# A change to a kernel

A Trainium2 kernel in Tile. Each change is traced through the code before it is run; then its result is given, and at the end why.

## The inputs

From the reference program:

~~~python
D_MODEL = 1024
BATCH = 1
SEQ = 512
DEPTH = 1
PLE_DIM = 256
D_FF = 2816
N_HEADS = 8
N_KV_HEADS = 2
HEAD_DIM = 64
HEADS_PER_GROUP = N_HEADS // N_KV_HEADS
NSA_WIDTH = N_HEADS * HEAD_DIM
KV_WIDTH = N_KV_HEADS * HEAD_DIM
S5_WIDTH = D_MODEL - NSA_WIDTH
S5_GROUP = 16
S5_GROUPS = S5_WIDTH // S5_GROUP
S5_STATE = 64
CMP_LEN = 32
CMP_STRIDE = 16
CMP_HIDDEN = 256
SEL_BLOCK = 64
SEL_TOPK = 16
WINDOW = 512
Q_BLOCK = 128
ROPE_THETA = 10000.0
RMS_EPS = 1e-6
NEG = -1e30
BIG = 1e9
IN_COLS = NSA_WIDTH + 6 * KV_WIDTH + 3 * N_HEADS + S5_WIDTH
kernel_name = "hybrid_nsa_s5_macaron_block"
~~~

The reference program's inputs, by name, type and shape:

~~~text
x: float32 [1, 512, 1024]
p: float32 [1, 1, 512, 256]
norm_ffn1: float32 [1, 1024]
ffn1_w1: float32 [1, 1024, 2816]
ffn1_w3: float32 [1, 1024, 2816]
ffn1_w2: float32 [1, 2816, 1024]
norm_mix: float32 [1, 1024]
w_in: float32 [1, 1024, 1816]
cmp_pe_k: float32 [1, 32, 64]
cmp_pe_v: float32 [1, 32, 64]
cmp_wk1: float32 [1, 2048, 256]
cmp_wk2: float32 [1, 256, 64]
cmp_wv1: float32 [1, 2048, 256]
cmp_wv2: float32 [1, 256, 64]
s5_a_re: float32 [1, 32, 64]
s5_a_im: float32 [1, 32, 64]
s5_log_dt: float32 [1, 32]
s5_b_re: float32 [1, 32, 64, 16]
s5_b_im: float32 [1, 32, 64, 16]
s5_c_re: float32 [1, 32, 16, 64]
s5_c_im: float32 [1, 32, 16, 64]
s5_d: float32 [1, 32, 16]
s5_w_glu: float32 [1, 512, 512]
s5_b_glu: float32 [1, 512]
w_out: float32 [1, 1024, 1024]
norm_ffn2: float32 [1, 1024]
ffn2_w1: float32 [1, 1024, 2816]
ffn2_w3: float32 [1, 1024, 2816]
ffn2_w2: float32 [1, 2816, 1024]
norm_ple: float32 [1, 1024]
w_ple_gate: float32 [1, 1024, 1024]
w_ple: float32 [1, 256, 1024]
norm_final: float32 [1024]
~~~

## The kernel

This version passes the check below. Parts that the changes do not touch are left out, as marked.

~~~python
import math
from contextlib import ExitStack, nullcontext
import numpy as np
import concourse.bass as bass
import concourse.tile as tile
from concourse import mybir
from concourse._compat import with_exitstack
F32 = mybir.dt.float32
FR = mybir.dt.float32r
BF = mybir.dt.bfloat16
I32 = mybir.dt.int32
AF = mybir.ActivationFunctionType
OP = mybir.AluOpType
AX = mybir.AxisListType
D_MODEL = 1024
SEQ = 512
PLE_DIM = 256
D_FF = 2816
KT = D_MODEL // 128
FT_N = D_FF // 128
CHUNKS = [range(0, 6), range(6, 12), range(12, 17), range(17, 22)]
UNIT = 1024
NEG = -1e30
MAGIC = 12582912.0
LOG2E = 1.4426950408889634
NG = 32
GC = 4
NCH = NG // GC
def _ffn_order():
    order = []
    for c, fl in enumerate(CHUNKS):
        order.append(("up", fl[0]))
        if c:
            order.append(("down", c - 1))
        order.extend(("up", f) for f in fl[1:])
    order.append(("down", len(CHUNKS) - 1))
    return order
FFN_ORDER = _ffn_order()
def _unit_widths():
    w = []
    def ffn():
        for kind, i in FFN_ORDER:
            w.extend([UNIT, UNIT] if kind == "up" else [UNIT] * len(CHUNKS[i]))
    ffn()
    w.extend([UNIT] * 12)
    w.extend([840, 840, 560])
    w.extend([UNIT] * 8)
    w.extend([UNIT] * 2)
    w.extend([UNIT] * 8)
    w.extend([UNIT] * 2)
    ffn()
    w.extend([UNIT] * 8)
    return w
UNIT_W = _unit_widths()
UNIT_OFF = np.concatenate([[0], np.cumsum(UNIT_W)]).tolist()
@with_exitstack
def block_kernel(ctx: ExitStack, tc: tile.TileContext, a: dict, out: bass.AP):
    nc = tc.nc
    V, S, G, PE = nc.vector, nc.scalar, nc.gpsimd, nc.tensor
    PS = bass.MemoryType.PSUM
    pers = ctx.enter_context(tc.tile_pool(name="pers", bufs=1, side="right"))
    ring = ctx.enter_context(tc.tile_pool(name="ring", bufs=1, side="right"))
    psum = ctx.enter_context(tc.tile_pool(name="psum", bufs=2, space=PS))
    dram = ctx.enter_context(tc.tile_pool(name="dram", bufs=1, space=bass.MemoryType.DRAM))
    def pad(pool, n):
        if n:
            pool.tile([128, n // 4], F32, name="pad", bufs=1)
    def bank(tag, shape=(128, 512), dt=F32):
        return psum.tile(list(shape), dt, tag=tag, name="ps_" + tag)
    h = pers.tile([128, KT, SEQ], F32, name="h")
    pad(pers, PADS[0])
    xv = a["xT"].rearrange("(k p) t -> p k t", p=128)
    gains = pers.tile([128, 4, KT], F32, name="gains")
    raws, loads = {}, {}
    def load_unit(i, q, parts=None):
        w = UNIT_W[i]
        raw = ring.tile([128, UNIT], F32, tag="raw", name="raw", bufs=4)
        src = a["wpack"][128 * UNIT_OFF[i]:128 * UNIT_OFF[i + 1]]
        raws[i] = raw
        if parts is None:
            loads[i] = q.dma_start(raw[:, :w], src.rearrange("(p c) -> p c", c=w))
            return None
        src = src.rearrange("(n p c) -> n p c", p=128, n=len(parts))
        return [lambda c=c, i=i: q.dma_start(raw[:, c], src[i]) for i, c in enumerate(parts)]
    PARTS = [slice(i * 256, i * 256 + 256) for i in range(UNIT // 256)]
    w0, w1 = (load_unit(i, nc.sync, PARTS) for i in range(2))
    nc.scalar.dma_start(gains, a["gains"])
    for k in range(KT):
        if k % 2 == 0:
            w0[k // 2]()
        nc.sync.dma_start(h[:, k, :], xv[:, k, :])
        if k % 2 == 0:
            w1[k // 2]()
    load_unit(2, nc.sync)
    load_unit(3, nc.sync)
    ident = pers.tile([128, 128], F32, name="ident")
    nc.sync.dma_start(ident, a["ident"])
    identb = pers.tile([128, 128], BF, name="identb")
    G.tensor_copy(identb, ident)
    onesr = pers.tile([128, 128], FR, name="ones")
    ones = onesr.bitcast(F32)
    G.memset(ones, 1.0)
    pinned = tc.keep_in_program_order
    def mm(o, lhsT, rhs, start, stop, **kw):
        return PE.matmul(o, lhsT, rhs, start=start, stop=stop, **kw)
    unit_i = [0]
    wz = ring.tile([128, UNIT], FR, tag="hi", name="wz", bufs=3)[:, :SEQ // 2].bitcast(BF)
    V.memset(wz, 0.0)
    cold = bank("D")
    for i in range(COLD):
        pinned(mm(cold, wz[:, :128], wz, True, True))
    def unit(raw_only=False, keep=None, q=nc.scalar, after=None, at=None):
        i = unit_i[0] if at is None else at
        if at is None:
            unit_i[0] += 1
        w = UNIT_W[i]
        if i not in raws:
            load_unit(i, q)
        raw = raws.pop(i)
        if raw_only:
            return raw
        return split(raw, (slice(0, w),), keep, after)
    def free(i):
        return i
    def split_parts(raw, parts, keep=None, after=None, kept=free):
        pool, n = (keep, 5) if keep else (ring, 3)
        hi = pool.tile([128, UNIT], FR, tag="hi", name="hi", bufs=n)
        lo = pool.tile([128, UNIT], FR, tag="lo", name="lo", bufs=n)
        for c in parts:
            p, q = S.copy(hi[:, c], raw[:, c]), None
            with tc.issue_after(after.ins) if after else nullcontext():
                q = V.tensor_tensor(lo[:, c], raw[:, c], hi[:, c].bitcast(F32), OP.subtract)
            kept(p), kept(q)
            yield hi, lo
    def split(raw, parts=(slice(0, UNIT),), keep=None, after=None, kept=free):
        return list(split_parts(raw, parts, keep, after, kept))[-1]
    def mm3(o, wh, wl, xh, xl, first, last, kept=free):
        kept(mm(o, wh, xh, first, False))
        kept(mm(o, wh, xl, False, False))
        kept(mm(o, wl, xh, False, last))
    xpool = ctx.enter_context(tc.tile_pool(name="xpool", bufs=1))
    npool = ctx.enter_context(tc.tile_pool(name="npool", bufs=1, side="right"))
    class Norm:
        def __init__(self, gi, pool):
            self.gi = gi
            self.xh = pool.tile([128, KT, SEQ], FR, tag="xh", name="xh")
            self.xl = pool.tile([128, KT, SEQ], FR, tag="xl", name="xl")
            self.acc = npool.tile([128, SEQ], F32, tag="acc", name="acc", bufs=1)
        def split_k(self, k):
            g = gains[:, self.gi, k:k + 1]
            p = self.scaled = S.activation(self.xh[:, k, :], h[:, k, :], AF.Copy, scale=g)
            self.last = V.scalar_tensor_tensor(self.xl[:, k, :], h[:, k, :], g, self.xh[:, k, :].bitcast(F32),
                                               OP.mult, OP.subtract)
            return p, self.last
        def square(self, k, adder, tmp=None):
            if k == 0:
                return S.activation(self.acc, h[:, k, :], AF.Square)
            else:
                sq = tmp(k) if tmp else npool.tile([128, SEQ], F32, tag="sq", name="sq", bufs=1)
                S.activation(sq, h[:, k, :], AF.Square)
                if k == 1 and self.gi in WIDE:
                    adder.scalar_tensor_tensor(self.acc, self.acc, D_MODEL / 128 * 1e-6, sq, OP.add, OP.add)
                else:
                    adder.tensor_tensor(self.acc, self.acc, sq, OP.add)
        def feed(self, k):
            self.split_k(k)
            self.square(k, V)
        def quarter(self, r, c):
            return [[x[:, 4 * r + k, 256 * c:256 * c + 256] for x in (self.xh, self.xl)] for k in range(4)]
        def finish(self, pin=False):
            ah, al, t = (npool.tile([128, SEQ], d, tag=g, name=n, bufs=1)
                         for g, n, d in (("dg", "ah", FR), ("sq", "al", FR), ("dg", "nw", F32)))
            y = self.rb = npool.tile([128, SEQ], F32, tag="rb", name="rb", bufs=1)
# ... lines 174 to 185 left out
    class Scaled(Norm):
        def __init__(self, gi, pool):
            self.gi = gi
            self.acc = npool.tile([128, SEQ], F32, tag="acc", name="acc", bufs=1)
        def feed(self, k):
            self.square(k, V)
        def spread(self, tmp, xpool, pool, pb):
            self.rb = pb
            self.xh, self.xl = (xpool.tile([128, KT, SEQ], FR, tag=n, name=n) for n in ("xh", "xl"))
            xs = [tmp() for _ in range(KT // 2)]
            def row(k):
                return xs[k // 2][:, k % 2]
            def scale(k):
                pinned(V.scalar_tensor_tensor(row(k), h[:, k, :], gains[:, self.gi, k:k + 1], pb, OP.mult, OP.mult))
                S.copy(self.xh[:, k], row(k))
# ... lines 201 to 206 left out
            def quarter(r, c, i):
                return xs[2 * r + i][:, :, 256 * c:256 * c + 256]
            def combine(n, a, b, op):
                t = tmp().rearrange("p a (b c) -> p (a b) c", c=256)
                with tc.issue_after(self.last.ins):
                    for i in range(2):
                        V.tensor_tensor(t[:, 2 * i:2 * i + 2], a(i), b(i), op)
                hi = pool.tile([128, 4, 256], FR, name=f"sh{n}")
                lo = pool.tile([128, 4, 256], FR, name=f"sl{n}")
                S.copy(hi, t)
                V.tensor_tensor(lo, t, hi.bitcast(F32), OP.subtract)
                return [(hi[:, k], lo[:, k]) for k in range(4)], lambda i: t[:, 2 * i:2 * i + 2]
# ... lines 219 to 224 left out
    def rsqrt_rows(parts, nb, pin=False, beside=None):
        steps = rsqrt_steps(parts, nb, pin, beside=beside)
        next(steps)
        return next(steps)
    def rsqrt_steps(parts, nb, pin=False, pin_last=False, beside=None):
# ... lines 230 to 235 left out
        ms, ri, t = (npool.tile([128, 4], F32, tag=n, name=n, bufs=2)[:, :nb] for n in ("ms", "ri", "nt"))
# ... lines 237 to 246 left out
        dg = npool.tile([128, 4, 128], FR if split_rows else F32, tag="dg", name="dg")[:, :nb]
        if split_rows:
            rh, rl = (npool.tile([128, 4], d, tag=n, name=n, bufs=1) for n, d in (("rh", FR), ("rl", F32)))
            dl = npool.tile([128, 4, 128], FR, tag="sq", name="dl", bufs=1)
# ... lines 251 to 270 left out
    def dump_h():
        for k in range(KT):
            nc.sync.dma_start(out.rearrange("(k p) t -> p k t", p=128)[:, k, :], h[:, k, :])
    negh = pers.tile([128, 4], F32, name="negh")
    G.memset(negh, -0.5)
    def ffn(nrm, done, pools, plain, bg=None, first=None):
        wait = next(bg) if bg else None
        fast = bg is None
        with ExitStack() as fctx:
            hp, fp, cp, xp = pools
            hid, ahead = {}, []
            def hidden(f, t3):
                hq = hp.tile([128, 2, SEQ], FR, tag="hq", name="hq")
                hh, hl = hq[:, 0], hq[:, 1]
                if fast or f >= plain:
                    S.copy(hh, t3)
                else:
                    V.tensor_copy(hh, t3)
                V.tensor_tensor(hl, t3, hh.bitcast(F32), OP.subtract)
                hid[f] = (hh, hl)
            def up_fast(f):
                r0 = unit(True).rearrange("p (b c) -> p b c", b=2)
                r1 = unit(True).rearrange("p (b c) -> p b c", b=2)
                u0 = split(r0.rearrange("p b c -> p (b c)"))
                s13 = cp.tile([128, 2, 512], F32, tag="s13", name="s13", bufs=1)
                V.tensor_tensor(s13, r0, r1[:, 0:1].to_broadcast([128, 2, 512]), OP.add)
                made = []
                u1 = split(s13.rearrange("p b c -> p (b c)"), kept=made.append)
                aa = xp.tile([128, 2, 512], FR, tag="aa", name="aa")
                ah, al = aa[:, 0], aa[:, 1]
                with tc.issue_after(made[0].ins):
                    S.copy(ah, r1[:, 1])
                V.tensor_tensor(al, r1[:, 1], ah.bitcast(F32), OP.subtract)
                s24 = cp.tile([128, 2, 512], F32, tag="s24", name="s24", bufs=1)
                V.tensor_tensor(s24[:, 0], s13[:, 1], r0[:, 0], OP.add)
                V.tensor_tensor(s24[:, 1], s24[:, 0], r1[:, 1], OP.add)
                made2 = []
                u2 = split(s24.rearrange("p b c -> p (b c)"), kept=made2.append)
                zx, zy, zz = bank("A"), bank("B"), bank("D")
                lo, hi = slice(0, 256), slice(256, 512)
                def product(o, w, half, x, first):
                    for k in range(4):
                        sl = slice(512 * half + k * 128, 512 * half + (k + 1) * 128)
                        for i, (a_, b_) in enumerate(((0, 0), (0, 1), (1, 0))):
                            mm(o, w[a_][:, sl], x[k][b_], first and k + i == 0, k == 3 and i == 2,
                               skip_group_check=True)
                def copied(n, o):
                    t = cp.tile([128, 256], F32, tag=n, name=n)
                    S.copy(t, o)
                    return t
                product(zx[:, lo], u0, 0, nrm.quarter(0, 0), True)
                p1 = copied("p1", zx[:, lo])
                product(zz[:, hi], u0, 1, nrm.t[3], True)
                p = {}
                def seventh():
                    product(zy[:, lo], u1, 0, nrm.t[2], True)
                    p[7] = copied("p7", zy[:, lo])
                def fifth():
                    product(zz[:, lo], u1, 1, nrm.t[0], False)
                    p[5] = copied("p5", zz[:, lo])
                for step in (fifth, seventh) if fast and f == plain else (seventh, fifth):
                    step()
                p7, p5 = p[7], p[5]
                product(zx[:, lo], (ah, al), 0, nrm.quarter(1, 0), False)
                product(zy[:, lo], u2, 0, nrm.t[1], False)
                product(zz[:, lo], u2, 1, nrm.quarter(1, 1), False)
                t1 = fp.tile([128, SEQ], F32, tag="t1", name="t1")
                t3 = fp.tile([128, SEQ], F32, tag="t3", name="t3")
                e = cp.tile([128, 256], F32, tag="e", name="e")
                with tc.issue_after(made2[0].ins):
                    S.activation(t1[:, lo], zx[:, lo], AF.Silu)
                V.tensor_tensor(e, zy[:, lo], p1, OP.subtract)
                V.tensor_tensor(t1[:, hi], p7, e, OP.subtract)
                V.tensor_tensor(t3[:, hi], e, p5, OP.subtract)
                V.tensor_tensor(t1[:, hi], t1[:, hi], zz[:, lo], OP.add)
                V.tensor_tensor(t3[:, lo], e, zz[:, hi], OP.add)
                S.activation(t1[:, hi], t1[:, hi], AF.Silu)
                V.tensor_tensor(t3, t1, t3, OP.mult)
                hidden(f, t3)
                paced(t3)
            def paced(t3):
                if bg and wait is not None:
                    state["step"] = pace.tile([128, 1], F32, tag="step", name="step", bufs=3)
                    V.tensor_copy(state["step"], t3[:, 0:1])
            def renorm(k):
                row = k, k + KT // 2
                xs = [fp.tile([128, SEQ], F32, tag=n, name="xr") for n in ("t1", "t3")]
                raw = ring.tile([128, 2, SEQ], F32, tag="raw", name="xraw", bufs=4)
                for i, k_ in enumerate(row):
                    nc.sync.dma_start(raw[:, i], xv[:, k_, :])
                for i, (k_, t) in enumerate(zip(row, xs)):
                    V.scalar_tensor_tensor(t, raw[:, i], gains[:, nrm.gi, k_:k_ + 1], nrm.rb, OP.mult, OP.mult)
                    S.copy(nrm.xh[:, k_, :], t)
                    V.tensor_tensor(nrm.xl[:, k_, :], t, nrm.xh[:, k_, :].bitcast(F32), OP.subtract)
                c = slice(0, 256), slice(256, 512)
                t = xp.tile([128, 4, 256], F32, tag="aa", name="xt")
                sums = [xp.tile([128, 4, 256], FR, name=f"{n}{k}") for n in ("sh", "sl")]
                for i in range(4):
                    nrm.t[i].append([x[:, i] for x in sums])
                V.tensor_tensor(t[:, 0], xs[0][:, c[0]], xs[0][:, c[1]], OP.subtract)
                V.tensor_tensor(t[:, 1], xs[1][:, c[1]], t[:, 0], OP.add)
# ... lines 372 to 375 left out
            def up_pair():
                w00, w01, w10 = (unit(after=a_) for a_ in (None, nrm.last, nrm.last))
                z = [[bank("A"), bank("B")] for _ in range(2)]
                def part(f, j, w, k, i):
                    sl = slice(k * 128, (k + 1) * 128)
                    x_ = (nrm.xh, nrm.xl, nrm.xh)[i]
                    pinned(mm(z[f][j], w[i // 2][:, sl], x_[:, k, :], k + i == 0, k == KT - 1 and i == 2))
                def row(fs, k):
                    for f, j, w, n in ((0, 0, w00, 3), (0, 1, w01, 2), (1, 0, w10, 2)):
                        for i in range(n if f in fs else 0):
                            part(f, j, w, k, i)
                for fs, k in [((0,), 0), ((0,), 1), ((1,), 0), ((1,), 1)] + [((0, 1), k) for k in range(2, KT)]:
                    row(fs, k)
                w11 = unit()
                for f, j, w in ((0, 1, w01), (1, 0, w10)):
                    for k in range(KT):
                        part(f, j, w, k, 2)
                gate(0, z[0])
                for k in range(KT):
                    for i in range(3):
                        part(1, 1, w11, k, i)
                gate(1, z[1])
            def gate(f, z):
                t1 = fp.tile([128, SEQ], F32, tag="t1", name="t1")
                t3 = fp.tile([128, SEQ], F32, tag="t3", name="t3")
                S.activation(t1, z[0], AF.Silu)
                V.tensor_tensor(t3, t1, z[1], OP.mult)
                hidden(f, t3)
                paced(t3)
            def up(f):
# ... lines 406 to 409 left out
                wu = first if f == 0 and first else [ahead.pop() if ahead else unit(), unit()]
                z = [bank("C"), bank("C")] if f == 2 else [bank("A"), bank("B")]
                both = [(j, k) for j in range(2) for k in range(KT)]
                if f == 0:
                    both = [(j, k) for k in range(KT) for j in range(2)]
                for j, k in both:
                    sl = slice(k * 128, (k + 1) * 128)
                    mm3(z[j], wu[j][0][:, sl], wu[j][1][:, sl], nrm.xh[:, k, :], nrm.xl[:, k, :],
                        k == 0, k == KT - 1, pinned if f == 0 and first else free)
                if f == 0:
                    ahead.append(split(unit(True), kept=pinned))
                    p = pinned(nrm.square(0, V))
                    with tc.issue_after(p.ins):
                        for k in range(1, KT):
                            nrm.square(k, V, lambda k: fp.tile([128, SEQ], F32, tag=("t1", "t3")[k % 2], name="sq"))
                if not hasattr(nrm, "rb"):
                    nrm.finish()
                    state["rb"] = nrm.copied.ins
                if f > RENORM:
                    return gate(f, z)
                t1 = fp.tile([128, SEQ], F32, tag="t1", name="t1")
                t3 = fp.tile([128, SEQ], F32, tag="t3", name="t3")
                V.tensor_tensor(t1, z[0], nrm.rb, OP.mult)
                S.activation(t1, t1, AF.Silu)
                V.tensor_tensor(t3, z[1], nrm.rb, OP.mult)
                V.tensor_tensor(t3, t1, t3, OP.mult)
                hidden(f, t3)
                paced(t3)
            def down(fl, last, between=None):
                n = len(fl)
                o = {}
                order = [(m, j) for m in range(KT) for j in range(n)]
                if last:
                    order = [(m, j) for m in range(2) for j in range(n - 1)] + [(m, n - 1) for m in range(2)]
                    order += [(m, j) for m in range(2, KT) for j in range(n)]
                us = {}
                for m, j in order:
                    if j == 0:
                        o[m] = bank("C")
                    i, q = divmod(m * n + j, 8)
                    if i not in us:
                        us[i] = unit()
                    sl = slice(q * 128, (q + 1) * 128)
                    mm3(o[m], us[i][0][:, sl], us[i][1][:, sl], *hid[fl[j]], j == 0, j == n - 1,
                        pinned if last and m < 2 else free)
                    if j < n - 1:
                        continue
                    V.scalar_tensor_tensor(h[:, m, :], o[m], 0.5, h[:, m, :], OP.mult, OP.add)
                    if last:
                        done(m)
                    if between and m % 2 == 0:
                        between(m // 2)
            for kind, i in FFN_ORDER:
                if kind == "up":
                    up(i)
                    for _ in range(4):
                        if wait is not None and i >= wait:
                            wait = next(bg, None)
                else:
                    if bg and i == 1:
                        xp, cp = xp(fctx)
                    down(CHUNKS[i], i == len(CHUNKS) - 1, renorm if bg and i == 1 else None)
    s5i = dram.tile([128, NG, 256], F32, tag="s5i", name="s5i")
    fd, cd, sd = (s5i[:, :, i:j] for i, j in ((0, 128), (128, 192), (192, 256)))
    s5o = dram.tile([128, NG, 256], F32, tag="s5o", name="s5o")
    md, gd = (s5o[:, :, i:j] for i, j in ((0, 128), (128, 256)))
    r8 = pers.tile([128, NG], F32, name="r8")
    def s5_constants(sp, late_pool):
        yield 3
        if True:
            def paced(by=None):
                seen = late_pool.tile([128, 1], F32, tag="seen", name="seen")
                return tc.issue_after(G.tensor_copy(seen, state["step"] if by is None else by).ins)
            def t32(name, n=1):
                return sp.tile([128, n, NG], F32, name=name) if n > 1 else sp.tile([128, NG], F32, name=name)
            def late(dst, src):
                with tc.issue_after(loads[7].ins):
                    nc.scalar.dma_start(dst, src)
            prm = t32("prm", 3)
            late(prm, a["s5_prm"])
            bx = sp.tile([128, 2, NG, 16], F32, tag="bx", name="bx")
            late(bx, a["s5_b"])
            cx = sp.tile([128, 2, NG, 16], F32, name="cx")
            late(cx, a["s5_c"])
            dk = sp.tile([16, NG], F32, name="dk")
            late(dk, a["s5_dT"])
            sgn = late_pool.tile([128, 2], F32, name="sgn")
# ... lines 497 to 499 left out
            def exp(dst, src, w):
                xc, kk, f, p = (sp.tile([128, w], F32, tag=f"ex{i}", name=f"ex{i}") for i in range(4))
                ii = sp.tile([128, w], I32, tag="exi", name="exi")
# ... lines 503 to 514 left out
            PI = (3.140625, 9.67502593994140625e-4, 1.50995798977e-7)
            def reduce_pi(x, k, ph, mult):
                V.tensor_scalar(k, ph, 1.0 / (mult * math.pi), MAGIC, OP.mult, OP.add)
                V.tensor_scalar(k, k, -MAGIC, None, OP.add)
                src = ph
                for c in PI:
                    V.scalar_tensor_tensor(x, k, -c * mult, src, OP.mult, OP.add)
                    src = x
# ... lines 523 to 533 left out
            J = 9
            ph, px, kk, z = t32("ph", J), t32("px", J), t32("pk", J), t32("pz", J)
            sn, cs = (late_pool.tile([128, J, NG], F32, name=n) for n in ("sn", "cs"))
# ... lines 537 to 594 left out
            dd = sp.tile([16, NG, 16], F32, name="dd")
            V.tensor_tensor(dd, ident[:16, None, :16].to_broadcast([16, NG, 16]),
                            dk[:, :, None].to_broadcast([16, NG, 16]), OP.mult)
            b2 = sp.tile([128, 2, NG, 16], F32, name="b2")
            bt = sp.tile([128, NG, 16], F32, tag="bt", name="bt")
            def bc(t):
                return t[:, :, None].to_broadcast([128, NG, 16])
# ... lines 602 to 610 left out
            zz = late_pool.tile([128, 1, 112], F32, tag="zz", name="zz")
# ... lines 612 to 616 left out
            ft = sp.tile([128, NG, 8, 16], F32, tag="big0", name="ft")
# ... lines 618 to 627 left out
            fs = late_pool.tile([128, NG, 128], F32, tag="big1", name="fs")
# ... lines 629 to 634 left out
            gt = sp.tile([128, NG, 9, 16], F32, tag="big0", name="gt")
            cp = sp.tile([128, NG, 16], F32, name="cp")
            ct = sp.tile([128, NG, 16], F32, tag="bt", name="ct")
# ... lines 638 to 650 left out
            kt = late_pool.tile([16, NG, 128], F32, tag="big1", name="kt")
# ... lines 652 to 666 left out
            tcs = late_pool.tile([128, 2, NG, 64], F32, tag="big1", name="tcs")
            tc_, ts_ = tcs[:, 0], tcs[:, 1]
            w1 = late_pool.tile([128, NG, 32], F32, tag="bx", name="w1")
# ... lines 670 to 673 left out
            for j in range(6):
# ... lines 675 to 680 left out
                dr, di = tc_[:, :, n:2 * n], ts_[:, :, n:2 * n]
                t = w1[:, :, 0:n]
                with paced():
                    G.tensor_tensor(t, si, bi, OP.mult)
# ... lines 685 to 693 left out
    pace = ctx.enter_context(tc.tile_pool(name="pace", bufs=1, side="right"))
    def feed_next(gi, pool=xpool, kind=Norm):
        def done(m):
            if m == 0:
                state["n"] = kind(gi, pool)
            state["n"].feed(m)
        return done
    n1 = Norm(0, xpool)
    steps = [split_parts(unit(True), PARTS, kept=pinned) for _ in range(2)]
    first = [None, None]
    for k in range(KT):
        if k % 2 == 0:
            first[0] = next(steps[0])
        for p in n1.split_k(k):
            pinned(p)
        if k % 2 == 0:
            first[1] = next(steps[1])
    with ExitStack() as f1:
        hp1 = f1.enter_context(tc.tile_pool(name="hid", bufs=7, reuse_waits="tile"))
        pad(pace, PADS[4])
        fp1 = f1.enter_context(tc.tile_pool(name="ffn", bufs=2, side="right", reuse_waits="tile"))
        s5d = f1.enter_context(tc.tile_pool(name="s5d", bufs=1, side="right", reuse_waits="tile"))
        s5c = ExitStack()
        sp = s5c.enter_context(tc.tile_pool(name="s5c", bufs=1, side="right", reuse_waits="tile"))
        def combos(fctx):
            s5c.close()
            n1.t = [], [], [], []
            pool = fctx.enter_context(tc.tile_pool(name="sums", bufs=1, reuse_waits="tile"))
            pad(pool, XSHIFT)
            beside = fctx.enter_context(tc.tile_pool(name="combos", bufs=1, reuse_waits="tile"))
            pad(beside, 512 - XSHIFT)
            return pool, beside
        bg = s5_constants(sp, s5d)
        ffn(n1, feed_next(1), (hp1, fp1, None, combos), PLAIN[0], bg, first)
        for _ in bg:
            pass
# ... lines 730 to 733 left out
    ud = dram.tile([4, 8, 128, 64], F32, tag="ud", name="ud")
    qd = dram.tile([2, 128, 2, SEQ], F32, tag="qd", name="qd")
    kd = dram.tile([128, 2, SEQ], F32, tag="kd", name="kd")
    kcd = dram.tile([64, 2, SEQ], F32, tag="kcd", name="kcd")
    vcd = dram.tile([2, 64, SEQ], F32, tag="vcd", name="vcd")
    def mixer(ctx):
        mp = ctx.enter_context(tc.tile_pool(name="mix", bufs=1, reuse_waits="tile"))
        KA = mp.tile([128, 4, SEQ], FR, name="KA")
        KB = mp.tile([128, 4, SEQ], FR, name="KB")
        VL = mp.tile([128, 4, 4, 128], FR, name="VL")
        VLc = mp.tile([128, 2, 128], FR, name="VLc")
        KAc = mp.tile([128, 192], FR, name="KAc")
        ind = mp.tile([128, 128], FR, name="ind")
        pad(mp, 128)
        gp1 = mp.tile([128, 4, 24], F32, name="gp1")
        maskq = mp.tile([128, 128], BF, name="maskq")
        maskk = mp.tile([128, 128], BF, name="maskk")
        cmq = mp.tile([128, 4, 32], BF, name="cmq")
        for dst, n in ((maskq, "maskq"), (maskk, "maskk"), (cmq, "cmaskq"), (ind[64:128], "ind")):
            G.dma_start(dst, a[n])
        sel = mp.tile([48, 8], F32, name="sel")
        nc.sync.dma_start(sel, a["sel"])
        orow = mp.tile([48, 3], F32, name="orow")
        nc.sync.dma_start(orow, a["orow"])
        pe = mp.tile([128, 2, 16], F32, name="pe")
        nc.sync.dma_start(pe, a["pe"])
        w2 = mp.tile([128, 2, 2, 64], F32, name="w2")
        nc.sync.dma_start(w2, a["cmp_w2"])
        bglu = mp.tile([128, 4], F32, name="bglu")
        nc.sync.dma_start(bglu, a["b_glu"])
        zero = mp.tile([128, 1], F32, name="zero")
        pad(mp, PADS[1])
        G.memset(zero, 0.0)
        tp = ctx.enter_context(tc.tile_pool(name="tmp", bufs=1, reuse_waits="tile"))
        s5x = ExitStack()
        s5w = s5x.enter_context(tc.tile_pool(name="s5w", bufs=2, reuse_waits="tile"))
        def fills():
            for br in range(2):
                V.tensor_copy(KB[64:112, 2 * br:2 * br + 2, :],
                              orow[:, br + 1:br + 2, None].to_broadcast([48, 2, SEQ]))
            V.tensor_scalar(bglu, bglu, 0.5, None, OP.mult)
            V.tensor_copy(VLc.rearrange("p g d -> p (g d)"), zero[:, 0:1].to_broadcast([128, 256]))
            V.tensor_copy(KAc, zero[:, 0:1].to_broadcast([128, 192]))
        at = {}
# ... lines 778 to 781 left out
        def proj(name, tag="A", beside=None):
            wu = unit(at=next(at[name]))
            o = bank(tag)
            for k in range(KT):
                sl = slice(k * 128, (k + 1) * 128)
                for j, (w_, x_) in enumerate(((0, nm.xh), (0, nm.xl), (1, nm.xh))):
                    p = mm(o, wu[w_][:, sl], x_[:, k, :], k + j == 0, k == KT - 1 and j == 2)
                    if beside is not None:
                        pinned(p)
                if beside and k in beside:
                    beside[k]()
            return o
        table = []
        def act(*args, **kw):
            with tc.issue_after(table[0].ins):
                S.activation(*args, **kw)
        def gelu2(o, x, w, tag):
            t = (npool if tag == "acc" else tp).tile([128, SEQ], F32, tag=tag, name="gt", bufs=1)[:, :w]
            act(t, x, AF.Square)
            V.scalar_tensor_tensor(t, t, 1 / 0.044715, x, OP.add, OP.mult)
            act(t, t, AF.Tanh, scale=math.sqrt(2 / math.pi) * 0.044715)
            V.scalar_tensor_tensor(o, t, 1.0, x, OP.add, OP.mult)
        def s5_input():
            norm = rsqrt_steps([nm.acc], 4, True, True)
            out = []
            def spread():
                nm.ri, pb = next(norm)
                nm.rb = npool.tile([128, SEQ], F32, tag="rb", name="rb", bufs=1)
                c = V.tensor_copy(nm.rb, pb)
                for t, raw in zip((cosr, sinr), ropes):
                    V.tensor_tensor(t, raw, nm.rb, OP.mult)
                with tc.issue_after(c.ins):
                    fills()
            sides = {SUMS_U: lambda: next(norm)}, {CAST_U: spread}, {}, None
            for m in range(4):
                out.append(proj("u", TU[m % 2], sides[m]))
                for i in (() if m == 0 else (0, 1) if m == 1 else (m,)):
                    ut = mp.tile([128, 8, 64], F32, tag="ut", name="ut", bufs=2)
# ... lines 820 to 824 left out
        turn = mp.tile([128, 2, SEQ], F32, tag="turn", name="turn")
        cosr, sinr = turn[:, 0], turn[:, 1]
        ropes = []
        for i in range(2):
            raw = tp.tile([128, SEQ], F32, tag=f"r{i + 1}", name="rope")
            nc.gpsimd.dma_start(raw, a["rope"][:, i])
            ropes.append(raw)
        u8 = s5w.tile([128, NG, 64], F32, tag="u8", name="u8", bufs=1)
        zs = [s5w.tile([128, 2, GC, 64], F32, name="z", bufs=1, tag=f"z{i}") for i in range(2)]
        for z in zs:
            G.memset(z[:, :, :, 0:1], 0.0)
        def s5_in(j):
            si_ = s5w.tile([128, GC, 256], F32, tag="si", name="si", bufs=3)
            G.dma_start(si_, s5i[:, GC * j:GC * j + GC])
            so = s5w.tile([128, 3, GC, 128], F32, tag="so", name="so")
# ... lines 840 to 847 left out
            t1, t2 = (s5w.tile([128, GC, 64], F32, tag=n, name=n, bufs=1) for n in ("t1", "t2"))
# ... lines 849 to 852 left out
            vv = s5w.tile([128, GC, 64], F32, tag="vv", name="vv", bufs=1)
# ... lines 854 to 860 left out
        def swapped(so, after):
            with tc.issue_after(after.ins):
                for r in (0, 64):
                    S.copy(so[1][64 - r:128 - r], so[0][r:r + 64, :, 128:256])
# ... lines 865 to 878 left out
        def s5_back(m, yc):
            p = bank(TP, (128, 64, 8))
            for t in range(8):
                PE.transpose(p[:, :, t], yc[:, t], ident[:64, :64])
            if m < 2:
                yt = mp.tile([128, SEQ], F32, tag="ut", name="yt", bufs=2)
            else:
                yt = npool.tile([128, SEQ], F32, tag=("sq", "dg")[m - 2], name="yt", bufs=1)
            S.copy(yt, p.rearrange("p c t -> p (c t)"))
            yts.append(yt)
        yts = []
        def s5_all():
# ... lines 891 to 893 left out
            for j in range(NCH):
                nxt = s5_in(j + 1) if j + 1 < NCH else None
                yield
                if j % 2 == 0:
                    ysb = s5w.tile([64, 8, 128], F32, tag="ysb", name="ysb", bufs=1)
# ... lines 899 to 905 left out
        def rotary(name, dst, tag):
# ... lines 907 to 909 left out
            a1, b1, a2, b2 = (tp.tile([128, SEQ], F32, tag=n, name=n) for n in ("r1", "rb1", "r2", "r3"))
# ... lines 911 to 919 left out
        def keys():
            yield from rotary("k", kd, "A")
            halves = slice(0, 64), slice(64, 128)
            kfs = [mp.tile([128, SEQ], F32, tag="ra", name="kf", bufs=2) for _ in range(2)]
# ... lines 924 to 933 left out
        def cmp_kv():
            o = proj("kc")
            ta = mp.tile([128, SEQ], F32, tag="ra", name="ra", bufs=2)
            tb = tp.tile([128, SEQ], F32, tag="rb1", name="rb1")
# ... lines 938 to 946 left out
            ta = mp.tile([128, SEQ], F32, tag="ra", name="ra", bufs=2)
# ... lines 948 to 971 left out
        def windows(src, i, dst):
            ev = []
            for g in range(2):
                st = tp.tile([128, SEQ], F32, tag=f"r{g + 1}", name="cst")
# ... lines 976 to 987 left out
        def cmp_all():
            kt = [tp.tile([128, SEQ], F32, tag=n, name="cs") for n in ("rb1", "r3")]
# ... lines 990 to 1008 left out
            KBc = state["KBc"] = mp.tile([128, 4, 2, 128], FR, tag="turn", name="KBc")
            G.dma_start(KBc.rearrange("p q g j -> p (q g j)"), a["kbc"])
            ht = tp.tile([128, SEQ], F32, tag="r3", name="ht")[:, :256]
# ... lines 1012 to 1015 left out
            hid = npool.tile([128, SEQ], F32, tag="acc", name="chid", bufs=1)[:, :256].rearrange("p (m c) -> p m c", m=2)
# ... lines 1017 to 1035 left out
        def glu():
# ... lines 1037 to 1041 left out
            for k in range(4):
                for p, n in ((yh, "eh"), (yl, "el")):
                    p.append(ap_.tile([128, 512], FR, tag=n, name="y" + n, bufs=4))
                S.copy(yh[k], yts[k])
                V.tensor_tensor(yl[k], yts[k], yh[k].bitcast(F32), OP.subtract)
            for m in range(4):
# ... lines 1048 to 1054 left out
                sg = mp.tile([128, SEQ], F32, tag="ra", name="sg", bufs=2)
# ... lines 1056 to 1080 left out
        nmax = mp.tile([128, 4, 3, 8], F32, name="nmax")
        den = mp.tile([128, 4, 3, 8], F32, name="den")
        def queries(qb):
            tq = slice(qb * 128, (qb + 1) * 128)
            def make():
                pool = mp if qb > 1 else ap_
                QA, QB = (pool.tile([128, 8, 128], FR, tag=n, name=n, bufs=2) for n in ("QA", "QB"))
                if qb > 1:
                    S.copy(QB[64:128], ind[64:128, None, :].bitcast(F32).to_broadcast([64, 8, 128]))
                else:
                    G.dma_start(QB[64:128].rearrange("p h q -> p (h q)"), a["ind8"])
                envs[qb].update(QA=QA, QB=QB)
                return QA, QB
            if qb == 3:
                QA, QB = make()
            qf = mp.tile([128, 4, 128], F32, tag="ra", name="qf", bufs=2)
            halves = slice(0, 64), slice(64, 128)
            def load(i):
                nc.sync.dma_start(qf[halves[i]], qd[i].rearrange("(h r) a t -> (r a) h t", h=4)[:, :, tq])
            load(0)
            if qb < 3:
                load(1)
                yield
                QA, QB = make()
# ... lines 1105 to 1113 left out
        def scores(qb, tags="B"):
            nk = (qb + 1) * 128
            QA, QB = envs[qb]["QA"], envs[qb]["QB"]
# ... lines 1117 to 1133 left out
        def compressed(*qbs):
            for qb in qbs:
                QA, QB = envs[qb]["QA"], envs[qb]["QB"]
# ... lines 1137 to 1142 left out
                ec = ap_.tile([128, 8, 32], F32, tag="ec", name="ec", bufs=1)
# ... lines 1144 to 1152 left out
        def shifts(q0, q1):
            n = 24 * (q1 - q0)
            cc = tp.tile([128, SEQ], FR, tag="rb1", name="cc")[:, :24 * 4].rearrange("p (q a c) -> p q a c", q=2, a=2)
            ccs.update({q0 + i: cc[:, i] for i in range(q1 - q0)})
            flat = "p q b h -> p (q b h)"
            t = tp.tile([128, SEQ], F32, tag="r3", name="lw")
# ... lines 1159 to 1179 left out
        def shift_rows(qb):
            ct = bank(CT, (48, 128))
            PE.transpose(ct, ccs[qb].rearrange("p a b -> p (a b)").bitcast(F32), ident)
            V.tensor_tensor(envs[qb]["QB"][64:112], ct[:, None, :].to_broadcast([48, 8, 128]),
                            sel[:, :, None].to_broadcast([48, 8, 128]), OP.mult)
        def values(qb, env):
            tq = slice(qb * 128, (qb + 1) * 128)
            QA, QB = env["QA"], env["QB"]
            for g in range(2):
# ... lines 1189 to 1193 left out
                for i, (br, kb) in enumerate(blocks):
# ... lines 1195 to 1208 left out
                    e = ap_.tile([128, 512], F32, tag="e", name="e", bufs=3)
                    eh = ap_.tile([128, 512], FR, tag="eh", name="eh", bufs=4)
# ... lines 1211 to 1215 left out
                    el = ap_.tile([128, 512], FR, tag="el", name="el", bufs=4)
# ... lines 1217 to 1223 left out
                t = ap_.tile([64, 2, 2, 128], F32, tag="pt", name="pt", bufs=1)
                S.copy(t.rearrange("p a b q -> p (a b q)"), po[64:128])
                o2 = ap_.tile([128, 2, 128], F32, tag="o2", name="o2")
# ... lines 1227 to 1232 left out
        oh = xpool.tile([128, KT, SEQ], FR, tag="xh", name="oh")
        ol = xpool.tile([128, KT, SEQ], FR, tag="xl", name="ol")
# ... lines 1235 to 1240 left out
        for step in PLAN.split():
            if step == "close":
                s5x.close()
                ap_ = ctx.enter_context(tc.tile_pool(name="att", bufs=2, reuse_waits="tile"))
# ... lines 1245 to 1258 left out
    x2pool = x2.enter_context(tc.tile_pool(name="xpool2", bufs=1, reuse_waits="tile"))
    pad(x2pool, XSHIFT)
    x2pad = x2.enter_context(tc.tile_pool(name="xpad2", bufs=1))
    pad(x2pad, 512 - XSHIFT)
    hp2 = x2.enter_context(tc.tile_pool(name="hid2", bufs=7, reuse_waits="tile"))
    fp2 = x2.enter_context(tc.tile_pool(name="ffn2", bufs=2, reuse_waits="tile"))
    pp = fp2.tile([128, 2, 512], F32, tag="s13", name="pp", bufs=1)
    nc.sync.dma_start(pp, a["pT"].rearrange("(k p) t -> p k t", p=128))
    ph = fp2.tile([128, 2, 512], FR, tag="s24", name="ph", bufs=1)
    pl = x2pool.tile([128, 2, 512], FR, tag="aa", name="pl")
# ... lines 1269 to 1272 left out
    for _ in out_half(range(4), feed_next(2, x2pool, Scaled), "AB"):
# ... lines 1274 to 1279 left out
    pled = dram.tile([D_MODEL, SEQ], F32, tag="pled", name="pled")
    norm2 = rsqrt_steps([n2.acc], 4, True, True)
    for m in range(KT):
# ... lines 1283 to 1285 left out
        for k in range(2):
# ... lines 1287 to 1292 left out
            if (m, k) == NORM_AT[1]:
                _, pb2 = next(norm2)
                n2.spread(lambda: hp2.tile([128, 2, SEQ], F32, tag="hq", name="xn"), xpool, x2pool, pb2)
        et = fp2.tile([128, SEQ], F32, tag=("t1", "t3")[m % 2], name="et")
# ... lines 1297 to 1301 left out
    with tc.tile_pool(name="gate", bufs=2, reuse_waits="tile") as gp:
        pad(gp, PADS[2])
        gf = gp.tile([128, KT], F32, tag="gf", name="gf", bufs=1)
        gp.tile([128, PADS[3] // 4], F32, name="gpad", bufs=1)
        ple = gp.tile([128, KT, SEQ], F32, tag="ple", name="ple", bufs=1)
# ... lines 1307 to 1309 left out
        acc = npool.tile([128, SEQ], F32, tag="acc", name="accf", bufs=1)
        hg = gp.tile([128, POOLED, SEQ], F32, tag="hg", name="hg", bufs=1)
        inv = gp.tile([128, SEQ // 2], F32, tag="inv", name="inv", bufs=1)
        wz = gp.tile([128, SEQ], BF, tag="wz", name="wz", bufs=1)
        G.memset(wz, 0.0)
        ov = out.rearrange("(k p) t -> p k t", p=128)
        def products(i, wu, cs, kept=free, beside={}):
            o = bank("AB"[i % 2])[:, :cs.stop - cs.start]
            for k in range(KT):
                sl = slice(k * 128, (k + 1) * 128)
                for j, (w_, x_) in enumerate(((0, ng.xh), (0, ng.xl), (1, ng.xh))):
                    kept(mm(o, wu[w_][:, sl], x_[:, k, cs], k + j == 0, k == KT - 1 and j == 2))
                if k in beside:
                    beside[k]()
            return o
        def gated(i, o, cs, kept=free, beside={}):
            n = cs.stop - cs.start
            t = gp.tile([128, SEQ], F32, tag="gt", name="gt")[:, :n]
# ... lines 1328 to 1336 left out
            sq = gp.tile([128, SEQ], F32, tag="gsq", name="gsq")[:, :n]
# ... lines 1338 to 1342 left out
            return sq
        def final(m, cs, pb, kept=free):
            kept(V.scalar_tensor_tensor(ple[:, m, cs], h[:, m, cs], gf[:, m:m + 1], pb, OP.mult, OP.mult))
        def gained(m, cs):
            S.activation(hg[:, m, cs], h[:, m, cs], AF.Copy, scale=gf[:, m:m + 1])
        def final_pool(m, cs, pb):
            G.tensor_tensor(ple[:, m, cs], hg[:, m, cs], pb, OP.mult)
        def store(m, cs, q):
            q.dma_start(ov[:, m:m + 2, cs], ple[:, m:m + 2, cs])
# ... lines 1352 to 1356 left out
        wl = {i: unit() for i in range(KT - 3, KT)}
        c0, c1 = slice(0, SEQ // 2), slice(SEQ // 2, SEQ)
        for i, wu in wl.items():
# ... lines 1360 to 1363 left out
        def ends(n):
            def emit():
                for m in [m for _, m in zip(range(n), rest)]:
                    final(m, c0, got[0], pinned)
            return emit
# ... lines 1369 to 1372 left out
        st = bank("D", (128, 4))[:, :2]
        def sums(t, first):
            for b in range(2):
                pinned(mm(st[:, b:b + 1], t[:, b * 128:(b + 1) * 128], ones[:, 0:1], first and not b,
                          not first and b == 1, skip_group_check=True))
        def warm(n):
            o = bank("C")
            for _ in range(n):
                pinned(mm(o, wz[:, :128], wz, True, True))
# ... lines 1382 to 1400 left out
POOLED = 2
COLD = 10
WARM = 9, 6
SUMS, CAST = 3, 2
SUMS_U, CAST_U = 7, 6
E = 2, 1, 3
PLAIN = 14, 2
RENORM = 12
WIDE = 0, 3
NORM_AT = (2, 0), (5, 1)
XSHIFT = 224
CT = "D"
VT = "CB", "CB", "C", "C"
TU, TQ, TW, TY, TP = "AD", "AA", "C", "D", "D"
TS = "AB", "AB", "BC", "BBBBBBBBBCBCBCBC"
GT = "acc", "acc", "acc", "r1"
PLAN = """u u u k s s u k k q s q s k Q p3 s s s k s Q s t3 t3 s t3 z t3 s s t3 s p3 s z c t3 t3 s s t3 t3 s g t3 c g t3 g t3
# ... lines 1418 to 1421 left out
DEBUG_STOP = None
PADS = 320, 0, 224, 24832, 60
def _pack_weights(x):
    f32 = np.float32
    units = []
    def add(arr):
        units.append(np.ascontiguousarray(arr, dtype=f32).reshape(-1))
    def up_tile(w, f):
        add(w[:, f * 128:(f + 1) * 128].reshape(KT, 128, 128).transpose(1, 0, 2))
    def m_major(w, ms, ks):
        tiles = [w[k * 128:(k + 1) * 128, m * 128:(m + 1) * 128] for m in ms for k in ks]
        for i in range(0, len(tiles), 8):
            add(np.concatenate(tiles[i:i + 8], axis=1))
    def half_tiles(w, v, f):
        for ws, hs in (((w, v), (0, 1)), ((v, w), (0, 1))):
            add(np.concatenate([t[512 * hf:512 * hf + 512, f * 128:(f + 1) * 128].reshape(4, 128, 128)
                                .transpose(1, 0, 2) for t, hf in zip(ws, hs)], axis=1))
    def ffn(w1, w3, w2, plain=FT_N):
        for kind, i in FFN_ORDER:
            if kind == "up" and i >= plain:
                half_tiles(w1, w3, i)
            elif kind == "up":
                up_tile(w1, i)
                up_tile(w3, i)
            else:
                m_major(w2, range(KT), CHUNKS[i])
# ... lines 1448 to 1480 left out
    for i in range(2):
        units[i] = units[i].reshape(128, UNIT // 256, 256).transpose(1, 0, 2).reshape(-1)
    return np.concatenate(units)
def _pairs(v, axis):
    return np.take(v, np.arange(64).reshape(2, 32).T.reshape(-1), axis=axis)
def _rope_tables():
    inv = np.float32(10000.0) ** (-np.arange(32, dtype=np.float32) / np.float32(32))
    ang = np.arange(SEQ, dtype=np.float32)[None, :] * inv.astype(np.float32)[:, None]
    t = np.stack([np.cos(ang.astype(np.float64)), np.sin(ang.astype(np.float64))], axis=1).astype(np.float32)
    return np.tile(t, (4, 1, 1))
def prep(x):
# ... lines 1492 to 1513 left out
    def dup(v):
        return np.concatenate([v, v], axis=0)
# ... lines 1516 to 1519 left out
    def pair(r, i):
        return c(np.stack([np.concatenate([r, i], axis=0), np.concatenate([i, r], axis=0)], axis=1))
# ... lines 1522 to 1527 left out
    return {
# ... lines 1529 to 1540 left out
        "ind8": c(np.tile(ind, (1, 8))),
# ... lines 1542 to 1553 left out
def kernel(**inputs):
    import concourse.bacc as bacc
    from concourse.bass_utils import run_bass_kernel_spmd
    arrays = prep(inputs)
    nc = bacc.Bacc("TRN2", target_bir_lowering=False, num_devices=1)
    aps = {n: nc.dram_tensor("in_" + n, v.shape, mybir.dt.from_np(v.dtype), kind="ExternalInput").ap()
           for n, v in arrays.items()}
    out = nc.dram_tensor("out_0", (D_MODEL, SEQ), F32, kind="ExternalOutput").ap()
    with tile.TileContext(nc, schedule_with_timeline_sim=True) as tc:
        block_kernel(tc, aps, out)
    r = run_bass_kernel_spmd(nc, [{"in_" + n: v for n, v in arrays.items()}], core_ids=[0])
    return np.ascontiguousarray(r.results[0]["out_0"].T)[None]
~~~

## The check

Each version is built for the chip and then run in the instruction-level simulator with its race detector on. The run must end, and the outputs must be finite and agree with the reference within bounds. A version can fail by a data race, a semaphore race, a deadlock, NaN or inf, wrong values, a read of memory that it has not written, or a refusal by the build. The simulator fills memory that was never written with NaN and refuses most reads of bytes that still belong to an earlier tile. Tile gives a tile its slot at its first write; tiles of one tag take their slots in the order in which the code first writes them, while other ready work may be reordered; a deadlock over slots is found when the kernel is built. The race detector takes semaphore waits and drains, with what follows from them, as order. Queue order serves between TensorE's matmuls and transposes, except in the row-tile case below; on another engine it does not order a compute instruction's write after an earlier compute instruction's read, whatever the distance. It also counts as data races, when nothing orders them, two engines on one PSUM bank and 32-partition quadrant, reads included; two matmuls from different row tiles of one tiling mode into one bank and quadrant; and two Pool instructions in which different Q7 cores both read or both write the same 16 partitions, the cores being counted from each operand's start partition. A wait on an engine's compute instruction covers its earlier compute instructions. Most reads of SBUF or PSUM bytes last written under another tensor's name are refused, padding included.

## Change 1, to the kernel above

~~~diff
--- before.py
+++ after.py
@@ -83,15 +83,13 @@
         src = src.rearrange("(n p c) -> n p c", p=128, n=len(parts))
         return [lambda c=c, i=i: q.dma_start(raw[:, c], src[i]) for i, c in enumerate(parts)]
     PARTS = [slice(i * 256, i * 256 + 256) for i in range(UNIT // 256)]
-    w0, w1 = (load_unit(i, nc.sync, PARTS) for i in range(2))
+    ws = [load_unit(i, nc.sync, PARTS) for i in range(3)]
     nc.scalar.dma_start(gains, a["gains"])
     for k in range(KT):
         if k % 2 == 0:
-            w0[k // 2]()
+            ws[0][k // 2]()
         nc.sync.dma_start(h[:, k, :], xv[:, k, :])
-        if k % 2 == 0:
-            w1[k // 2]()
-    load_unit(2, nc.sync)
+        ws[1 + k % 2][k // 2]()
     load_unit(3, nc.sync)
     ident = pers.tile([128, 128], F32, name="ident")
     nc.sync.dma_start(ident, a["ident"])
@@ -407,17 +405,27 @@
                     return up_fast(f)
                 if fast:
                     return None if f else up_pair()
-                wu = first if f == 0 and first else [ahead.pop() if ahead else unit(), unit()]
-                z = [bank("C"), bank("C")] if f == 2 else [bank("A"), bank("B")]
-                both = [(j, k) for j in range(2) for k in range(KT)]
                 if f == 0:
-                    both = [(j, k) for k in range(KT) for j in range(2)]
-                for j, k in both:
-                    sl = slice(k * 128, (k + 1) * 128)
-                    mm3(z[j], wu[j][0][:, sl], wu[j][1][:, sl], nrm.xh[:, k, :], nrm.xl[:, k, :],
-                        k == 0, k == KT - 1, pinned if f == 0 and first else free)
+                    zs = [[bank("A"), bank("B")] for _ in range(2)]
+                    first.append(zs[1])
+                    z = zs[0]
+                    for n, k in [(n, 2 * r + i) for r in range(KT // 2) for n in range(2) for i in range(2)]:
+                        sl = slice(k * 128, (k + 1) * 128)
+                        for j in range(1 if n else 2):
+                            wh, wl = first[2 * n + j]
+                            mm3(zs[n][j], wh[:, sl], wl[:, sl], nrm.xh[:, k, :], nrm.xl[:, k, :],
+                                k == 0, k == KT - 1, pinned)
+                    ahead.append(split(unit(True), kept=pinned))
+                else:
+                    wu = [None, ahead.pop()] if f == 1 else [unit(), unit()]
+                    z = first[3] if f == 1 else [bank("C"), bank("C")] if f == 2 else [bank("A"), bank("B")]
+                    for j, k in [(j, k) for j in range(2) for k in range(KT)]:
+                        if wu[j] is None:
+                            continue
+                        sl = slice(k * 128, (k + 1) * 128)
+                        mm3(z[j], wu[j][0][:, sl], wu[j][1][:, sl], nrm.xh[:, k, :], nrm.xl[:, k, :],
+                            k == 0, k == KT - 1)
                 if f == 0:
-                    ahead.append(split(unit(True), kept=pinned))
                     p = pinned(nrm.square(0, V))
                     with tc.issue_after(p.ins):
                         for k in range(1, KT):
@@ -440,7 +448,7 @@
                 o = {}
                 order = [(m, j) for m in range(KT) for j in range(n)]
                 if last:
-                    order = [(m, j) for m in range(2) for j in range(n - 1)] + [(m, n - 1) for m in range(2)]
+                    order = [(m, j) for m in range(2) for j in range(n - 1 - m)] + [(0, n - 1), (1, n - 2), (1, n - 1)]
                     order += [(m, j) for m in range(2, KT) for j in range(n)]
                 us = {}
                 for m, j in order:
@@ -699,15 +707,14 @@
             state["n"].feed(m)
         return done
     n1 = Norm(0, xpool)
-    steps = [split_parts(unit(True), PARTS, kept=pinned) for _ in range(2)]
-    first = [None, None]
+    steps = [split_parts(unit(True), PARTS, kept=pinned) for _ in range(3)]
+    first = [None] * 3
     for k in range(KT):
         if k % 2 == 0:
             first[0] = next(steps[0])
         for p in n1.split_k(k):
             pinned(p)
-        if k % 2 == 0:
-            first[1] = next(steps[1])
+        first[1 + k % 2] = next(steps[1 + k % 2])
     with ExitStack() as f1:
         hp1 = f1.enter_context(tc.tile_pool(name="hid", bufs=7, reuse_waits="tile"))
         pad(pace, PADS[4])
@@ -1478,7 +1485,7 @@
     ffn(x["ffn2_w1"][0], x["ffn2_w3"][0], x["ffn2_w2"][0], PLAIN[1])
     m_major(x["w_ple_gate"][0], range(8), range(8))
     assert [len(t) // 128 for t in units] == UNIT_W
-    for i in range(2):
+    for i in range(3):
         units[i] = units[i].reshape(128, UNIT // 256, 256).transpose(1, 0, 2).reshape(-1)
     return np.concatenate(units)
 def _pairs(v, axis):
~~~

### Trace

1. The hunks, in order.
- Hunk 1: units 0, 1, 2 load in four 256-column parts each; tag `raw` (bufs=4), `raws`, `loads`, sync queue.
- Hunk 2: `up(0)` opens two `A` and two `B` PSUM tiles and also runs the first product of f=1; `up(1)` runs only j=1. It touches `first`, `ahead`, tags `hi`/`lo` (bufs=3).
- Hunk 3: the order of (m, j) in the last `down`; bank tag `C`, `us`.
- Hunk 4: three `split_parts` generators instead of two; tags `hi`, `lo`, `raw`.
- Hunk 5: host packing of unit 2 becomes part-major.

2. Hunk 1 by hand. `ws[1 + k % 2][k // 2]()`: k=0 gives ws[0][0], ws[1][0]; k=1 gives ws[2][0]; k=4 gives ws[0][2], ws[1][2]; k=7 gives ws[2][3]. Each unit gets parts 0 to 3 once. The lambda binds the part index with `i=i` and each call of `load_unit` has its own `raw` and `src`. Units 0 to 3 fill the four `raw` slots as before. `loads[2]` is no longer set; the one printed reader is `loads[7]`, still set by a whole load. Hunk 5 reshapes unit 2 to (4, 128, 256), which is the `"(n p c) -> n p c"` view with n=4. Data and view agree.

3. Hunk 4, generator counts. `steps[0]` is advanced at k=0,2,4,6, `steps[1]` at k=0,2,4,6 and `steps[2]` at k=1,3,5,7: four yields each, matching four `PARTS`. Every column of `hi` and `lo` is written before the matmuls are traced.

4. Hunk 4, slots. Tag `hi` also holds `wz`: `ring.tile([128, UNIT], FR, tag="hi", name="wz", bufs=3)`. First writes go wz, hi0, hi1, hi2, which is four tiles on three slots. Can hi2 get one? `wz` is read only by the ten `cold` matmuls, pinned earlier on TensorE and dependent only on `V.memset(wz, 0.0)`. They finish without anything from ScalarE, so the slot frees and `S.copy(hi[:, c], raw[:, c])` at k=1 proceeds. `lo` holds lo0, lo1, lo2 in three slots. No cycle forms here.

5. `up(0)` loop. The list runs r=0: (0,0),(0,1),(1,0),(1,1); r=3: (0,6),(0,7),(1,6),(1,7). For n=0, j in 0,1 reads `first[0]`, `first[1]` into `zs[0][0]`, `zs[0][1]`; for n=1, j=0 reads `first[2]` into `zs[1][0]`. Unit 2 is `up_tile(w1, 1)`, the j=0 weight of f=1. Each group sees k rising from 0 to 7, so `k == 0` starts and `k == KT - 1` stops it. `first` has three entries, so `first.append(zs[1])` lands at `first[3]`, the index `up(1)` reads. The second FFN takes the `fast` return and never reaches this code.

6. PSUM. Tags A, B, C, D at bufs=2 take eight banks. A holds `zs[0][0]` and `zs[1][0]`, two live tiles in two banks, so one group's start flag cannot clear the other's written-bits, which the Trainium skill's "PSUM — Partial Sum Buffer" page limits to the bank of the output. `zs[1][1]` is first written in `up(1)`. `up(2)` uses C, and `up(3)` takes A and B once the f=0 readers `V.tensor_tensor(t1, z[0], nrm.rb, OP.mult)` and `V.tensor_tensor(t3, z[1], nrm.rb, OP.mult)` are done. `nrm.finish()` needs a bank in lines left out. If that were A, its tile would need `z[0]` released, whose reader needs `rb`: a cycle. The printed lines do not name the tag: `st = bank("D", (128, 4))` belongs to the tail. `up_pair` holds both A and both B slots too, but after its norm is finished. This point stays open.

7. The fourth split. `ahead.append(split(unit(True), kept=pinned))` makes hi3 and lo3 while hi0..hi2 and lo0..lo2 fill all three slots. Which release frees a slot? hi0 and lo0 are last read by the matmuls at (0,7), j=0. Those need `xh`, `xl` from `split_k(7)` and the part-3 copies, all pinned before the copy into hi3. So ScalarE blocks on hi3 only until TensorE ends r=3, and TensorE needs nothing later on ScalarE or VectorE. The pinned `nrm.square(0, V)` follows the hi3 copy and is merely delayed. The wait resolves.

8. `up(1)`. `wu = [None, ahead.pop()]`: unit 3 is `up_tile(w3, 1)`; j=0 is skipped and j=1 writes `z[1] = zs[1][1]` with k=0..7, start and stop set. `z[0]` holds the completed product from step 5. The counter `unit_i` reads 3 after hunk 4, 4 after `up(0)`, still 4 after `up(1)`; the old code also ended `up(1)` at 4. `up(2)` draws units 4 and 5, loaded into `raw` slots freed by the finished splits. f=1 is not above `RENORM`, so both products are scaled by `nrm.rb`.

9. Hunk 3 with n=5. m=0 gives j=0..3, m=1 gives j=0..2, then (0,4),(1,3),(1,4). All ten pairs appear once, rising in j per m. `divmod(m * n + j, 8)`: (0,0..3) unit 0, q 0..3; (1,0..2) indices 5,6,7, unit 0; (0,4) index 4, unit 0; (1,3) index 8, unit 1, q 0; (1,4) index 9. `us[0]` is still drawn before `us[1]`, so the unit sequence is unchanged. `o[0]` and `o[1]` are two C tiles in separate banks. `done(0)` fires at (0,4), `done(1)` at (1,4), in order. The split for `us[1]` now comes after `done(0)` in trace order; it needs only one of three `hi` slots, and `hid` tiles are all present. The `Norm` made in `done(0)` reuses `xh` after the last up matmuls, which precede this `down`.

10. Space and operands. No tag gains buffers or size. The operands are the same float32r slices of `hi`, `lo`, `xh`, `xl`. New cross-engine reads, matmuls on `first[2]` and the copies from `raw` parts, go through tile accesses for which Tile draws the waits.

11. Weighing. Indices, packing, flags and unit counts close. The riskiest new access is the write of hi3 and lo3 with all three slots live, closed by the pinned f=0 matmuls depending only on work traced before `ahead.append(split(unit(True), kept=pinned))`. The remaining risk is a slot deadlock through the unseen bank tag in `finish`, which no printed line shows. The forecast is a pass.

Verdict before the run: it passes the check (chance of passing: 82 in 100).

### Result

The version passed the check.

## Why change 1 passed

A near version deadlocked:

~~~text
DeadlockException: Deadlock detected!
Tile raw_361 (needed by I-362, InstDMACopy from kernel.py::81) is waiting for a slot of tag 'raw' (without tag= or offset=, a tile's tag is its name) of pool 'ring' (bufs=4); all of that tag's slots are held by raw_69, raw_70, raw_71, raw_72.
Tile hi_150 (needed by I-152, InstTensorCopy from kernel.py::128) is waiting for a slot of tag 'hi' (without tag= or offset=, a tile's tag is its name) of pool 'ring' (bufs=3); all of that tag's slots are held by hi_134, hi_140, hi_146.
If the tiles on a line above must be live at the same time, raise bufs= for their tag or give some of them another tag.
[cut]
~~~

From that version to this one (the hunks that bear on the fault; 3 others are left out):

~~~diff
--- before.py
+++ after.py
@@ -406,23 +406,24 @@
                 if fast:
                     return None if f else up_pair()
-                if f < 2:
-                    z = first[4 + f] if f else None
-                else:
-                    wu = [unit(), unit()]
-                    z = [bank("C"), bank("C")] if f == 2 else [bank("A"), bank("B")]
                 if f == 0:
                     zs = [[bank("A"), bank("B")] for _ in range(2)]
-                    first.extend(zs)
+                    first.append(zs[1])
                     z = zs[0]
                     for n, k in [(n, 2 * r + i) for r in range(KT // 2) for n in range(2) for i in range(2)]:
                         sl = slice(k * 128, (k + 1) * 128)
-                        for j in range(2):
+                        for j in range(1 if n else 2):
                             wh, wl = first[2 * n + j]
                             mm3(zs[n][j], wh[:, sl], wl[:, sl], nrm.xh[:, k, :], nrm.xl[:, k, :],
                                 k == 0, k == KT - 1, pinned)
-                for j, k in [(j, k) for j in range(2) for k in range(KT)] if f > 1 else ():
-                    sl = slice(k * 128, (k + 1) * 128)
-                    mm3(z[j], wu[j][0][:, sl], wu[j][1][:, sl], nrm.xh[:, k, :], nrm.xl[:, k, :],
-                        k == 0, k == KT - 1)
+                    ahead.append(split(unit(True), kept=pinned))
+                else:
+                    wu = [None, ahead.pop()] if f == 1 else [unit(), unit()]
+                    z = first[3] if f == 1 else [bank("C"), bank("C")] if f == 2 else [bank("A"), bank("B")]
+                    for j, k in [(j, k) for j in range(2) for k in range(KT)]:
+                        if wu[j] is None:
+                            continue
+                        sl = slice(k * 128, (k + 1) * 128)
+                        mm3(z[j], wu[j][0][:, sl], wu[j][1][:, sl], nrm.xh[:, k, :], nrm.xl[:, k, :],
+                            k == 0, k == KT - 1)
                 if f == 0:
                     p = pinned(nrm.square(0, V))
@@ -707,6 +708,6 @@
         return done
     n1 = Norm(0, xpool)
-    steps = [split_parts(unit(True), PARTS, kept=pinned) for _ in range(4)]
-    first = [None] * 4
+    steps = [split_parts(unit(True), PARTS, kept=pinned) for _ in range(3)]
+    first = [None] * 3
     for k in range(KT):
         if k % 2 == 0:
@@ -714,6 +715,5 @@
         for p in n1.split_k(k):
             pinned(p)
-        for i in (2, 3) if k % 2 else (1,):
-            first[i] = next(steps[i])
+        first[1 + k % 2] = next(steps[1 + k % 2])
     with ExitStack() as f1:
         hp1 = f1.enter_context(tc.tile_pool(name="hid", bufs=7, reuse_waits="tile"))
~~~

The tight place is tag `hi` of pool `ring`: three slots (`pool, n = (keep, 5) if keep else (ring, 3)`). By the check's rule, a tile gets its slot at its first write, and a cycle over slots is found at build.

The near version opened `range(4)` generators ahead of the f=0 matmuls, and `for j in range(2)` read all four units in every round r. The first unit's `hi` is last read at k=7 in r=3, while r=0 already needs the fourth unit's `hi`. With the matmuls pinned, four tiles had to be live on three slots. The message fits: hi_150 waits on hi_134, hi_140 and hi_146, the three `hi` tiles first written before it, which by the order of the `next(steps[...])` calls are units 0 to 2. The wait of raw_361 likely follows, since the stalled splits never release raw_69 to raw_72. No program was built, so nothing reached a chip.

This version holds three units through the loop, by `range(3)` and `range(1 if n else 2)`. The fourth is written afterwards in `ahead.append(split(unit(True), kept=pinned))` and first read in `up(1)`. Its slot comes from unit 0, whose last reader, the matmul group at (0,7), needs only copies and `split_k` work traced earlier. `lo` follows the same count. The pass is a simulator result; the chip was not run.

The trace in hindsight. The forecast was right. Step 7 decided it: the fourth `hi`/`lo` pair waits only on the matmuls at (0,7), which depend on nothing traced later. Step 4 closed the same count for `wz`. Step 6 rested on left-out lines twice: the bank tag in `finish`, which it left open, and "after its norm is finished" for `up_pair`. The pass settles that doubt for the build: no slot cycle forms through that bank. Step 2's remark on `loads` covered printed readers only and said so.

To carry over. When a change preloads more tiles of one tag ahead of an interleaved, pinned matmul loop, count the tiles that the loop reads together against the tag's `bufs`. For any tile beyond that count, check that the release it waits for depends only on work traced before its first write.
